# A change to a kernel

A Trainium2 kernel in raw Bass. Each change is traced through the code before it is run; then its result is given, and at the end why.

## The inputs

From the reference program:

~~~python
D_MODEL = 1024
BATCH = 1
SEQ = 512
DEPTH = 2
GRID_W = 64
CTX_LEN = 256
HEAD_DIM = 64
ROPE_BASE = 10000.0
EPS = 1e-6
NEG = -1e30
A_Q_HEADS = D_MODEL // (2 * HEAD_DIM)
A_KV_HEADS = 2
WINDOW = 128
BLOCK = 128
B_DV = 128
B_DK = 64
B_HEADS = D_MODEL // (2 * B_DV)
GATE_RANK = 16
GATE_TAU = 16.0
GLA_CHUNK = 64
C_HEADS = D_MODEL // HEAD_DIM
NA_ROWS = 8
NA_COLS = 16
NA_QCOLS = 16
NA_KCOLS = 32
D_FF = -(-8 * D_MODEL // (3 * 256)) * 256
A_Q = A_Q_HEADS * HEAD_DIM
A_KV = A_KV_HEADS * HEAD_DIM
B_QK = B_HEADS * B_DK
B_V = B_HEADS * B_DV
AB_SIZES = (A_Q, A_KV, A_KV, B_QK, B_QK, B_V, B_V, GATE_RANK, GATE_RANK)
AB_SPLITS = [int(s) for s in np.cumsum(AB_SIZES)[:-1]]
AB_IN = int(sum(AB_SIZES))
AB_OUT = A_Q + B_V
N_EVEN = (DEPTH + 1) // 2
N_ODD = DEPTH // 2
kernel_name = "hybrid_window_gla_natten_dit_block"
_drawn_inputs = setup_inputs
def setup_inputs(seed: int = 0) -> dict:
    key = jax.random.key(seed)
    ks = jax.random.split(key, 24)
    f32 = jnp.float32
    nrm = lambda k, shape, fan_in: jax.random.normal(k, shape, f32) * fan_in ** -0.5
    gain = lambda k, shape: 1.0 + 0.02 * jax.random.normal(k, shape, f32)
    return {
        "x": jax.random.normal(ks[0], (BATCH, SEQ, D_MODEL), f32),
        "c": jax.random.normal(ks[1], (BATCH, D_MODEL), f32),
        "ctx": jax.random.normal(ks[2], (BATCH, CTX_LEN, D_MODEL), f32),
        "c_ctx": jax.random.normal(ks[3], (D_MODEL,), f32),
        "w_mod": 0.5 * nrm(ks[4], (DEPTH, D_MODEL, 6 * D_MODEL), D_MODEL),
        "b_mod": 0.02 * jax.random.normal(ks[5], (DEPTH, 6 * D_MODEL), f32),
        "g_mix_pre": gain(ks[6], (DEPTH, D_MODEL)),
        "g_mix_post": gain(ks[7], (DEPTH, D_MODEL)),
        "g_ffn_pre": gain(ks[8], (DEPTH, D_MODEL)),
        "g_ffn_post": gain(ks[9], (DEPTH, D_MODEL)),
        "w_ffn_in": nrm(ks[10], (DEPTH, D_MODEL, 2 * D_FF), D_MODEL),
        "w_ffn_out": nrm(ks[11], (DEPTH, D_FF, D_MODEL), D_FF),
        "ab_w_in": nrm(ks[12], (N_EVEN, D_MODEL, AB_IN), D_MODEL),
        "ab_w_out": nrm(ks[13], (N_EVEN, AB_OUT, D_MODEL), AB_OUT),
        "a_sink": jax.random.normal(ks[14], (N_EVEN, A_Q_HEADS), f32),
        "gla_gate_f_w": nrm(ks[15], (N_EVEN, GATE_RANK, B_QK), GATE_RANK),
        "gla_gate_f_b": 0.1 * jax.random.normal(ks[16], (N_EVEN, B_QK), f32),
        "gla_gate_b_w": nrm(ks[17], (N_EVEN, GATE_RANK, B_QK), GATE_RANK),
        "gla_gate_b_b": 0.1 * jax.random.normal(ks[18], (N_EVEN, B_QK), f32),
        "gla_norm_g": gain(ks[19], (N_EVEN, B_V)),
        "na_w_in": nrm(ks[20], (N_ODD, D_MODEL, 3 * D_MODEL), D_MODEL),
        "na_w_out": nrm(ks[21], (N_ODD, D_MODEL, D_MODEL), D_MODEL),
        "na_rel_bias": 0.1 * jax.random.normal(ks[22], (N_ODD, C_HEADS, 2 * NA_ROWS - 1, 2 * NA_COLS - 1), f32),
    }
def setup_inputs(seed=0):
    import zlib
    import numpy as np
    out = dict(_drawn_inputs(seed))
    spreads = {}
    factors = {'g_mix_pre': 4.401,
     'g_mix_post': 7.03,
     'g_ffn_pre': 5.18,
     'g_ffn_post': 7.042,
     'a_sink': 64.0,
     'gla_gate_f_b': 5.285,
     'gla_gate_b_b': 6.475,
     'gla_norm_g': 8.0,
     'na_rel_bias': 8.0}
    for name, (base, spread) in spreads.items():
        noise = np.random.default_rng([zlib.crc32(name.encode()), seed]).standard_normal(out[name].shape)
        drawn = base * np.exp(spread * noise) if base else spread * noise
        out[name] = __import__('jax').numpy.asarray(drawn.astype(out[name].dtype))
    for name, factor in factors.items():
        out[name] = (out[name] * factor).astype(out[name].dtype)
    return out
~~~

## The kernel

This version passes the check below. Parts that the changes do not touch are left out, as marked.

~~~python
from contextlib import ExitStack
import numpy as np
import concourse.bass as bass
from concourse import mybir
F32, F32R, BF16 = mybir.dt.float32, mybir.dt.float32r, mybir.dt.bfloat16
ALU, ACT = mybir.AluOpType, mybir.ActivationFunctionType
AX = mybir.AxisListType.X
P = 128
D = 1024
KT = D // P
SEQ, CTX = 512, 256
LT, CT = SEQ // P, CTX // P
# ... lines 13 to 29 left out
RAW, RING = 3, 3
BIAS_ROW = 31
BIAS_HEAD = 15 * BIAS_ROW
BIAS_PAD = 16
BIAS_RUN = 7 * BIAS_ROW + 48
L_TILES, C_TILES = list(range(LT)), list(range(LT, NT))
# ... lines 36 to 39 left out
def constants():
# ... lines 41 to 55 left out
    for tile in range(LT):
        qc = 16 * tile + col(np.arange(P))
        cs = np.clip(qc - 8, 0, GRID - 16)[:, None]
        kc = np.concatenate([8 * first + col(np.arange(CH * n)) for first, n in near_runs(tile)])[None]
# ... lines 60 to 64 left out
def weight_units(a):
# ... lines 66 to 109 left out
    begin("qk1")
# ... lines 111 to 115 left out
    begin("v1C")
    for k in range(KT):
        tm(w, k, [(0, 2 * D, D)])
    rows("out1L", a["na_w_out"][0], range(KT))
# ... lines 120 to 126 left out
def projection_steps():
# ... lines 128 to 132 left out
    for at, names in {
# ... lines 134 to 138 left out
            (6, 1): (("ds", 10), ("scores", 0))}.items():
        steps.setdefault(at, []).extend(names)
    for t in range(NT):
        steps[7 + t, 0] = [("out", t)] + ([("scores", t + 1)] if t + 1 < NT else [])
# ... lines 143 to 167 left out
def key_runs(layer, t, x):
    if layer == 1:
        near, at = [], 2 * P * x
        for first, n in near_runs(t):
            near.append((at, CH * first, CH * n))
# ... lines 173 to 175 left out
    for at, u in enumerate(window_keys(t)):
        if runs and at * P % 512 and runs[-1][1] + runs[-1][2] == u * P and u != LT:
            runs[-1] = (runs[-1][0], runs[-1][1], runs[-1][2] + P)
        elif runs and at * P % 512 and u == LT + 1:
            runs[-1] = (runs[-1][0], runs[-1][1], runs[-1][2] + P)
        else:
            runs.append((at * P, u * P, P))
    return runs
def build(nc, a, out):
    units, start = weight_units(a)
    late_steps, late_loads = late_rows()
    n_units = len(units)
    landed_value, count = [], [0] * RAW
    for u, parts in enumerate(units):
        count[u % RAW] += 16 * len(parts)
        landed_value.append(count[u % RAW])
    def unit_width(u):
        return sum(width for layout, _, width, _ in units[u] if layout != "bottom") * {"fm": KT, "four": 4}.get(units[u][0][0], 1)
    def sp(name):
        return start[name]
    by_dve = [False] * n_units
    for name, n, step in (("fi0C", 2 * FT, 2), ("fo0C", FT, 1), ("v1C", KT, 1)):
# ... lines 198 to 203 stand in the diff
            return scope.enter_context(nc.sbuf_tensor(name, shape, dt))
        x_res = sb("x_res", [P, NT, D])
        h_hi = sb("h_hi", [P, KT, TOK], F32R)
        with ExitStack() as early:
            x_t = sb("x_t", [P, KT, TOK], scope=early)
        h_lo = sb("h_lo", [P, KT, TOK], F32R)
        w_raw = sb("w_raw", [P, RAW, UNIT])
        w_hi = sb("w_hi", [P, RING, UNIT], F32R)
        w_lo = sb("w_lo", [P, RING, UNIT], F32R)
        with ExitStack() as early:
            state = sb("state", [P, 11, 4, P], scope=early)
        with ExitStack() as early:
            sb("before", [P, D], scope=early)
            rel = sb("rel", [P, 2, 8, BIAS_RUN], scope=early)
            on1 = sb("on1", [P, 2 * P], scope=early)
        with ExitStack() as early:
            sb("before_r", [P, 5 * D], scope=early)
            r_tok = sb("r_tok", [P, NT, 2 * RANK], scope=early)
# ... lines 222 to 334 left out
        TM = [("v0", 6), ("out0L", 4), ("out0C", 2), (("fo0L", 0), 4), (("fo0L", 1), 4), ("fo0C", 2), ("v1L", 4),
              ("v1C", 2), ("out1L", 4), (("fo1L", 0), 4), (("fo1L", 1), 4)]
# ... lines 337 to 341 left out
        POST = {"out0L": 0, "out0C": 4, "fo0L": 6, "fo0C": 10, "out1L": 12, "fo1L": 16}
# ... lines 343 to 357 left out
        def low_ready(s):
            return (w_lo_dve if by_dve[s] else w_lo_done), low_no[s] + 1
# ... lines 360 to 399 left out
        def mod_load(eng, m):
# ... lines 401 to 405 left out
            elif mod_free(m):
# ... lines 407 to 429 left out
        def low_part(eng, u):
            width = unit_width(u)
            eng.wait_ge(w_hi_done, u + 1)
            if u >= RING:
                eng.wait_ge(w_used, u - RING + 1)
            eng.tensor_tensor(w_lo[:, u % RING, 0:width], w_raw[:, u % RAW, 0:width],
                              w_hi[:, u % RING, 0:width].bitcast(F32), ALU.subtract).then_inc(low_ready(u)[0], 1)
# ... lines 437 to 459 left out
        def rel_load(g, part=0):
            b, r = divmod(part, 8)
            p = 64 * b + 8 * r
            first = BIAS_PAD + (8 * g + 7) * BIAS_HEAD + (7 - r) * BIAS_ROW - 1 - 8 * b
            first = 2 * BIAS_PAD + 16 * BIAS_HEAD - 1 - (first + BIAS_RUN - 1)
            return rel[p:p + 8, g], bass.AP(a["rel_rev"].tensor, first, [[1, 8], [BIAS_HEAD, 8], [1, BIAS_RUN]])
        gb_after = [0, 6, 12, 16]
        gb_need = {"out0L": 1, "out0C": 1, "fo0L": 2, "fo0C": 2, "out1L": 3, "fo1L": 4}
        tm_name = {"out0L": "out0L", "out0C": "out0C", "fo0C": "fo0C", "out1L": "out1L"}
# ... lines 469 to 471 left out
        def post_place(name, i):
            return x_res[:, LT + i % 2, :] if name in ("out1L", "fo1L") else full[:].rearrange("p k n -> p (k n)")
# ... lines 474 to 482 left out
        def tm_bank(name, i):
            if name in (("fo0L", 0), ("fo1L", 0)):
                return (4, 6, 2, 0)[i]
            return {"out0L": (4, 6, 0, 2), "out0C": (4, 6), "v1L": (4, 6, 0, 2), "v1C": (4, 6)}.get(
# ... lines 487 to 507 left out
        def _(sync):
# ... lines 509 to 522 left out
            for u, parts in enumerate(units):
                if u in (sp("v0") + 1, sp("v0") + 2):
                    first = KT + 4 * (u - sp("v0") - 1)
                    for m in range(first, first + 4):
# ... lines 527 to 552 left out
                for layout, at, width, src in parts:
# ... lines 554 to 557 left out
                    elif layout == "four":
# ... lines 559 to 567 left out
        def _(pool):
# ... lines 569 to 574 left out
            def feed(s):
                while fed[0] <= s:
                    if not by_dve[fed[0]]:
                        low_part(pool, fed[0])
                    fed[0] += 1
# ... lines 580 to 608 left out
                    pre("ffn0L", 0)
                    feed(sp("out0C") + 1)
            feed(sp("out0C") + 2)
            for i in range(1, LT):
                pre("ffn0L", i)
                feed(sp("out0C") + i + 2)
            feed(sp(("fi0L", 0)) + RING - 1)
            for i in range(CT):
                post("out0C", i)
            for i in range(CT):
                pre("ffn0C", i)
            feed(sp("fi0C") + RING - 1)
            for j in range(2 * LT):
                if j == 0 or j % 2 and j < 2 * LT - 1:
                    post("fo0L", (j + 1) // 2)
                feed(sp("fi0C") + 2 * j + RING + 1)
                if j % 2:
                    pre("mix1", j // 2)
# ... lines 627 to 632 stand in the diff
            pool.wait_ge(w_used, sp("qk1"))
# ... lines 634 to 641 stand in the diff
                    if p:
                        pool.wait_ge(at_r, 2 * (PAIR0[1] + p - 1) + x + 1)
                    at = 0
                    for first, n in near_runs(t):
                        top = BIAS_RUN - 1 - 8 * (first - 2 * t + 2)
                        run = rel[:, g, 7 - (2 * f + x), top:top + 1]
                        run = bass.AP(run.tensor, run.offset, [list(run.ap[0]), [-8, n], [-BIAS_ROW, 8], [-1, 8]])
                        last = pool.tensor_tensor(split(bias_m[:, 4 * P * x + at:4 * P * x + at + CH * n]), run,
                                                  split(near_b[:, t, at:at + CH * n]), ALU.add)
                        at += CH * n
                    last.then_inc(at_b, 1)
                if p < 4:
                    if p == 0:
                        pool.wait_ge(pre_xs, PRE["mix1"] + NT)
                    pool.wait_ge(v_act, NT + LT)
                    u, rows = (2, 0, 3, 1)[p], slice(0, 64) if p % 2 == 0 else slice(64, P)
# ... lines 658 to 663 stand in the diff
                if i:
                    pre("ffn1L", i - 1)
                if i == 2:
                    post("out1L", 3)
            feed(sp(("fi1L", 0)))
            pre("ffn1L", 2)
            pre("ffn1L", 3)
            feed(sp(("fi1L", 0)) + 1)
            feed(sp(("fo1L", 1)) + FH - 1)
            for i in range(LT):
                post("fo1L", i)
        @block.scalar
        def _(act):
            fed = [0]
            junk_written = []
            def square(src, ssq, done, value, into=junk):
                if junk_written:
                    act.wait_ge(*junk_written.pop())
                act.activation(into[:, 0:src.shape[1]], src, ACT.Square, accum_out=ssq).then_inc(done, 1)
                junk_written.append((done, value))
            def feed(s):
                while fed[0] <= min(s, n_units - 1):
                    u = fed[0]
                    width = unit_width(u)
                    act.wait_ge(landed[u % RAW], landed_value[u])
                    if u >= RING:
                        act.wait_ge(w_used, u - RING + 1)
                    act.activation(w_hi[:, u % RING, 0:width], w_raw[:, u % RAW, 0:width],
                                   ACT.Copy).then_inc(w_hi_done, 1)
                    fed[0] += 1
# ... lines 694 to 740 left out
            def ffn_in(name, n_js, width, hooks=None, in_front=None):
                s, f0 = sp(name), FI[name]
                for j in range(n_js):
                    f = f0 + j
                    feed(s + 2 * j + RING - 1)
                    act.wait_ge(w_used, s + 2 * j + 1)
                    if f >= 2:
                        act.wait_ge(ff_full, f - 1)
                    act.activation(silu_g[:, f % 2, 0:width], ps(2 * (f % 2), 0, width), ACT.Silu)\
                        .then_inc(ff_silu, 1)
                    feed(s + 2 * j + RING)
                    if in_front and j in in_front:
                        in_front[j]()
                    act.wait_ge(ff_full, f + 1)
                    act.activation(hid_hi[:, j * width:(j + 1) * width], hid_f[:, f % 2, 0:width], ACT.Copy)\
                        .then_inc(ff_hi, 1)
                    feed(s + 2 * j + RING + 1)
                    if hooks and j in hooks:
# ... lines 759 to 765 stand in the diff
                    m = min(s_cols(layer, p), 4 * P)
                    act.wait_ge(at_ta, q0 + p + 1)
                    if p >= 2:
                        act.wait_ge(at_o, 2 * (q0 + p - 1))
                    act.activation(turned_probs(layer, p)[:, 0, 0:m], ps(4, 0, m), ACT.Copy).then_inc(at_ea, 1)
                    if s_cols(layer, p) > m:
                        act.wait_ge(at_t5, fifths(layer, p))
                        act.activation(turned_probs(layer, p)[:, :, m:m + P],
                                       ps(4, 0, 2 * P).rearrange("p (x n) -> p x n", x=2), ACT.Copy).then_inc(at_e5, 1)
                def softmax(p):
                    n, c = s_cols(layer, p), c0 + p // 2
                    act.wait_ge(at_m, q0 + p + 1)
                    for x in range(2):
                        head = 2 * (p % 2) + x
                        act.activation(prob[:, p % 2, x, 0:n], prob[:, p % 2, x, 0:n], ACT.Exp,
                                       bias=negm[:, c % 2, head:head + 1], scale=SCALE if layer == 0 else 1.0,
                                       accum_out=rowsum[:, c % 2, head:head + 1]).then_inc(at_p, 1)
                def inverse_rows(c):
                    act.wait_ge(at_rr, 4 * (c0 + c + 1))
                    if c0 + c:
                        act.wait_ge(at_lo, c0 + c)
                    act.activation(mixed_out(layer), ps(6 + (c0 + c) % 2, 2 * P, 4 * P), ACT.Copy).then_inc(at_rc, 1)
                def high(c):
                    t, g, f = pairs[2 * c]
                    src = mixed_out(layer).rearrange("p (f n) -> p f n", f=2)
                    act.wait_ge(at_on, c0 + c + 1)
                    if layer == 0:
                        act.activation(h_hi[:, f:f + 2, t * P:(t + 1) * P], src, ACT.Copy).then_inc(at_hi, 1)
                        return
                    for i in range(2):
                        dst, order = group_out(layer, t, g, f + i)
# ... lines 797 to 811 stand in the diff
                        act.activation(sm[:, c % 2, 1, :], sm[:, c % 2, 0, :], ACT.Exp).then_inc(at_sink, 1)
                    if p % 2 == 0 and p >= 4:
                        high(p // 2 - 2)
            act.dma_start(x_res[:, 0:LT, :], a["x"][0].rearrange("(t p) d -> p t d", p=P)).then_inc(x_in, 16)
            act.dma_start(x_res[:, LT:NT, :], a["ctx"][0].rearrange("(t p) d -> p t d", p=P)).then_inc(ctx_in, 16)
            act.wait_ge(gw_zero, 1)
            act.dma_start(gw[0:RANK, 0:BQK], a["gla_gate_f_w"][0]).then_inc(gw_in, 16)
            act.dma_start(gw[RANK:2 * RANK, BQK:], a["gla_gate_b_w"][0]).then_inc(gw_in, 16)
            act.dma_start(gw[2 * RANK:, 0:BQK], a["gla_gate_f_b"]).then_inc(gw_in, 16)
            act.dma_start(gw[2 * RANK:, BQK:], a["gla_gate_b_b"]).then_inc(gw_in, 16)
            act.wait_ge(par_done, 1)
            act.wait_ge(c_zero, 1)
            act.activation(c_pad[:, :, 0:2], par_col[:, 68:84].rearrange("p (v k) -> p k v", v=2), ACT.Silu)\
                .then_inc(c_done, 1)
            def take_turned(i):
                act.wait_ge(pre_tr, i + 1)
                act.activation(x_t[:, 0:4, i * P:(i + 1) * P],
                               ps(pre_bank("mix0", i), 0, 4 * P).rearrange("p (k n) -> p k n", k=4),
                               ACT.Copy).then_inc(pre_half, 1)
# ... lines 831 to 858 left out
            def in0_unit(i):
# ... lines 860 to 869 left out
                elif i < 4:
# ... lines 871 to 886 left out
            for i in range(13):
# ... lines 888 to 894 left out
                        act.activation(la[:, n, :], la[:, n, :], ACT.Ln, bias=one_col[:]).then_inc(gl_ln, 1)
                    mod_copy(3)
                if i == 2:
                    gla_decay(2)
                    gla_decay(3)
                    gla_decay(4)
                if i == 3:
                    mod_copy(4)
                for m in in0_later.get((i, 0), ()):
                    mod_load(act, m)
                if i >= 7:
                    gla_square(i - 7)
                in0_unit(i)
                if i == 1:
                    gla_decay(0)
                    gla_decay(1)
                if i == 2:
                    gla_decay(5)
# ... lines 913 to 919 stand in the diff
                if i == 2:
                    feed(sp("out0C") + 1)
                    pre_square("ffn0L", 0, L_TILES, (post_x, POST["out0L"] + 1))
            feed(sp("out0C") + 2)
            for i in range(1, LT):
                pre_square("ffn0L", i, L_TILES, (post_x, POST["out0L"] + i + 1))
                feed(sp("out0C") + i + 2)
            for i in range(LT):
                pre_high("ffn0L", i, L_TILES)
                feed(sp("out0C") + i + 6)
            feed(sp(("fi0L", 0)) + RING - 1)
            for i in range(CT):
                post_square("out0C", i, KT)
            for i in range(CT):
                pre_square("ffn0C", i, C_TILES, (post_x, POST["out0C"] + i + 1))
            ffn_in(("fi0L", 0), FH, SEQ,
                   {1: lambda: [pre_high("ffn0C", i, C_TILES) for i in range(CT)], 7: lambda: mod_copy(5),
                    9: lambda: gate_store(1), 10: lambda: mod_copy(6)})
            for n in range(6):
                feed(sp(("fo0L", 0)) + RING + n)
                for m in late_loads[("fo0L", 0), n]:
                    mod_load(act, m)
            feed(sp(("fi0L", 1)) + RING - 1)
            ffn_in(("fi0L", 1), FH, SEQ,
                   {1: lambda: mod_copy(7), 3: lambda: mod_copy(8), 5: lambda: gate_store(2), 6: lambda: mod_copy(9),
                    7: lambda: gate_load(act, 1), 10: lambda: mod_copy(10)})
            feed(sp("fi0C") + RING - 1)
            in_front = {max(2 * i - 1, 0): (lambda i=i: post_square("fo0L", i)) for i in range(LT)}
            hooks = {2 * i + 1: (lambda i=i: pre_square("mix1", i, L_TILES, (post_x, POST["fo0L"] + i + 1)))
                      for i in range(LT)}
            hooks |= {10 + 3 * i: (lambda i=i: pre_high("mix1", i, L_TILES)) for i in range(LT)}
            ffn_in("fi0C", FT, CTX, hooks, in_front)
# ... lines 952 to 960 stand in the diff
                act.wait_ge(w_used, s + 1)
                bank = qk_bank(i)
                if i == KT:
                    act.wait_ge(pre_lo, PRE["mix1"] + NT)
                if KT <= i < KT + 4:
                    for part in range(8 * (i - KT), 8 * (i - KT) + 8):
                        act.dma_start(*rel_load(part // 16, part % 16)).then_inc(rel_in, 16)
                if i < KT:
                    act.activation(c_q[:, i, :], ps(bank, 0, SEQ), ACT.Copy, scale=SCALE).then_inc(fe1_act, 1)
                    if i == 4:
                        for t in C_TILES:
                            pre_high("mix1", t, range(NT))
                    if i == 6:
                        gate_load(act, 2)
                else:
                    act.activation(c_k[:, i - KT, 0:SEQ], ps(bank, 0, SEQ), ACT.Copy)
                    act.activation(c_k[:, i - KT, SEQ:], ps(bank + 1, 0, CTX), ACT.Copy).then_inc(fe1_act, 1)
            def layer1_values(name, tiles):
# ... lines 979 to 989 stand in the diff
                if i:
                    pre_square("ffn1L", i - 1, L_TILES, (post_x, POST["out1L"] + i))
            pre_high("ffn1L", 0, L_TILES, whole=False)
            feed(sp(("fi1L", 0)))
            post_square("out1L", 3, KT)
            pre_square("ffn1L", 2, L_TILES, (post_x, POST["out1L"] + 3))
            pre_round("ffn1L", 0, L_TILES)
            pre_high("ffn1L", 1, L_TILES, whole=False)
            pre_square("ffn1L", 3, L_TILES, (post_x, POST["out1L"] + 4))
            pre_round("ffn1L", 1, L_TILES)
            feed(sp(("fi1L", 0)) + 1)
            pre_high("ffn1L", 2, L_TILES, whole=False)
            pre_high("ffn1L", 3, L_TILES, whole=False)
            pre_round("ffn1L", 2, L_TILES)
            pre_round("ffn1L", 3, L_TILES)
            ffn_in(("fi1L", 0), FH, SEQ, {6: lambda: mod_copy(11), 8: lambda: gate_store(3),
                                          10: lambda: gate_load(act, 3)})
            feed(sp(("fi1L", 1)) + RING - 1)
# ... lines 1008 to 1012 left out
        def _(dve):
# ... lines 1014 to 1102 left out
            def feed(s):
                while fed[0] <= s:
                    if by_dve[fed[0]]:
                        low_part(dve, fed[0])
                    fed[0] += 1
            def ffn_in(name, n_js, width, hooks=None):
                s, f0 = sp(name), FI[name]
                for j in range(n_js):
# ... lines 1111 to 1124 left out
                    if by_dve[s + 1]:
                        feed(s + 2 * j + 2 + RING)
            def attention(layer):
# ... lines 1128 to 1199 left out
                n_pairs = len(pairs)
                for p in range(n_pairs + 4):
                    if p < n_pairs:
# ... lines 1203 to 1205 left out
                    if p % 2 == 0 and 2 <= p <= n_pairs:
                        inverse(p // 2 - 1)
                    if 1 <= p <= n_pairs:
                        evacuate(p - 1)
                    if p % 2 == 0 and p >= 4 and p // 2 - 2 < n_pairs // 2:
# ... lines 1211 to 1414 left out
            attention(0)
# ... lines 1416 to 1422 left out
            for i in range(CT):
                pre_scale("ffn0C", i, C_TILES)
            ffn_in(("fi0L", 0), FH, SEQ, {1: lambda: pre_rest("ffn0C", C_TILES, scaled=2),
# ... lines 1426 to 1434 left out
                    feed(sp("fi0C") + 1)
            feed(sp("fi0C") + RING)
            mix1 = range(NT)
            hooks = {2 * i: (lambda i=i: post_norm("fo0L", i, i)) for i in range(LT)}
            hooks |= {5: lambda: pre_scale("mix1", 0, mix1), 7: lambda: pre_scale("mix1", 1, mix1),
                      3: lambda: modulation(10)}
            for i in range(LT):
                hooks[10 + 3 * i] = lambda i=i: pre_modulate("mix1", i, mix1)
                hooks[11 + 3 * i] = lambda i=i: (pre_scale("mix1", i + 2, mix1) if i + 2 < LT else None,
                                                 pre_low("mix1", i, mix1))
            ffn_in("fi0C", FT, CTX, hooks)
            feed(sp("fo0C") + FT - 1)
            for i in range(CT):
                post_norm("fo0C", i, LT + i, FT)
            for i in range(LT, NT):
                pre_scale("mix1", i, mix1)
            for i in range(LT, NT):
                pre_modulate("mix1", i, mix1)
# ... lines 1453 to 1458 stand in the diff
                    pre_scale("ffn1L", i - 1, L_TILES)
            pre_modulate("ffn1L", 0, L_TILES)
            post_norm("out1L", 3, 3, KT)
            pre_low("ffn1L", 0, L_TILES)
            pre_modulate("ffn1L", 1, L_TILES)
            pre_scale("ffn1L", 2, L_TILES)
            pre_scale("ffn1L", 3, L_TILES)
            pre_low("ffn1L", 1, L_TILES)
            pre_modulate("ffn1L", 2, L_TILES)
            pre_modulate("ffn1L", 3, L_TILES)
            pre_low("ffn1L", 2, L_TILES)
            pre_low("ffn1L", 3, L_TILES)
            ffn_in(("fi1L", 0), FH, SEQ, {7: lambda: modulation(11)})
            take_half(("fo1L", 0), FH)
            ffn_in(("fi1L", 1), FH, SEQ)
            for i in range(LT):
                add_half(("fo1L", 1), "fo1L", i, FH)
                if i:
# ... lines 1477 to 1479 left out
        def _(pe):
# ... lines 1481 to 1490 left out
            def product3(s, sta, mov, outs, first, last, done=None):
                order = [("hi", "hi"), ("hi", "lo"), ("lo", "hi")]
                for n, (x, y) in enumerate(order):
                    for o in outs:
                        mm = pe.matmul(o[0], sta(x, o), mov(y, o), start=first and n == 0, stop=last and n == 2)
                return mm
            def fm_unit(s, outs, done=True, middle=None):
                split_ready(s)
                w = {"hi": w_hi[:, s % RING], "lo": w_lo[:, s % RING]}
# ... lines 1500 to 1507 left out
            def tm_product(name, n_units, act, tiles, where, ready=None, before=None, after=None, tail=0,
                           between=None, first_order=None):
                s0 = sp(name)
                def one(k, i, t, last):
                    s = s0 + k
                    w = {"hi": w_hi[:, s % RING], "lo": w_lo[:, s % RING]}
# ... lines 1514 to 1520 left out
                    elif k == n_units - 1:
                        mm.then_inc(tm_done, 1)
                for k in range(n_units - tail):
# ... lines 1524 to 1531 left out
                    if after:
                        after(k)
                for i, t in enumerate(tiles) if tail else ():
                    for k in range(n_units - tail, n_units):
# ... lines 1536 to 1609 left out
                                bank = 2 * (f % 2) + up
                                if half == 0:
                                    claim(bank)
                                at, n = half * width // 2, width // 2
                                fm_unit(s + up, [(ps(bank, at, at + n), col0 + at, n)], half == 1)
                                read_by((bank,), (ff_full, f + 1) if up else (ff_silu, f + 1))
                        continue
                    for up in range(2):
                        bank = 2 * (f % 2) + up
                        claim(bank)
                        fm_unit(s + 2 * j + up, [(ps(bank, 0, width), col0, width)])
                        read_by((bank,), (ff_full, f + 1) if up else (ff_silu, f + 1))
                    if hooks and j in hooks:
                        hooks[j]()
            def ffn_out(name, fi, n_units, tiles, width, base, tail=0):
                f0 = FI[fi]
                hid = {"hi": hid_hi, "lo": hid_lo}
                tm_product(name, n_units,
# ... lines 1628 to 1634 stand in the diff
                    t, g, f = pairs[p]
                    n = s_cols(layer, p)
                    banks = [[scores_bank(layer, p, x) + i for i in range(-(-n // 512))] for x in range(2)]
                    claim(*banks[0], *banks[1])
                    if layer == 0 and p < 4:
                        pe.wait_ge(rope_done, f + 2)
                    runs = [key_runs(layer, t, x) for x in range(2)]
                    for i in range(len(runs[0])):
                        for x in range(2):
                            rows = slice(64 * x, 64 * x + 64)
                            if layer == 0:
                                q, kk = a_q[rows, f, t * P:(t + 1) * P], a_k[rows]
                            else:
                                q, kk = c_q[rows, 4 * g + f, t * P:(t + 1) * P], c_k[rows, 4 * g + f]
                            at, col, width = runs[x][i]
                            mm = pe.matmul(ps(scores_bank(layer, p, x), at, at + width), q, kk[:, col:col + width],
                                           start=at % 512 == 0, stop=i == len(runs[x]) - 1, skip_group_check=True)
                            if i == len(runs[x]) - 1:
                                mm.then_inc((at_sa, at_sb)[x], 1)
                    for x in range(2):
                        read_by(banks[x], (at_r, 2 * (q0 + p) + x + 1))
# ... lines 1656 to 1696 left out
                        pe.wait_ge(at_e5, fifths(layer, p))
                    n = s_cols(layer, p) // P
                    for j in range(n):
                        for x in range(2):
                            mm = pe.matmul(ps(bank, at, at + P, 64 * x, 64 * x + 64), value_tile(p, x, j),
                                           turned_probs(layer, p)[:, x, j * P:(j + 1) * P], start=j == 0,
                                           stop=j == n - 1, skip_group_check=True)
                            if j == n - 1:
                                mm.then_inc(at_o, 1)
                def norms(c):
                    bank = 6 + (c0 + c) % 2
                    pe.wait_ge(at_rinv, c0 + c + 1)
                    for i in range(2):
                        for x in range(2):
                            r = sm[:, (c0 + c) % 2, 3, 2 * i + x:2 * i + x + 1]
                            mm = pe.matmul(ps(bank, (2 + i) * P, (3 + i) * P, 64 * x, 64 * x + 64),
                                           bass.AP(r.tensor, r.offset, [list(r.ap[0]), [0, 64]]), ident[:],
                                           start=True, stop=True, skip_group_check=True)
# ... lines 1715 to 1724 stand in the diff
                    if p >= 2:
                        values(p - 2)
                        if p % 2 == 1:
                            norms(p // 2 - 1)
            pe.wait_ge(par_in, 16 * 9)
            pe.wait_ge(ident_in, 16)
            pe.transpose(ps(6, 0, 96), par_rows[0:96, 0, :], ident[0:96, 0:96]).then_inc(par_turned, 1)
            pe.transpose(ps(7, 0, 84), par_rows[0:84, 1, :], ident[0:84, 0:84]).then_inc(par_turned, 1)
            read_by((6, 7), (par_done, 1))
            pe.wait_ge(c_done, 1)
            def keep_busy(bank, n):
                for _ in range(n):
                    pe.matmul(ps(bank, 0, 256), ident[:], x_res[:, 0, 0:256], start=True, stop=True, skip_group_check=True)
            for m in range(KT):
                modulation_rows([m])
                if 1 <= m <= NT:
                    pre_turn("mix0", [m - 1])
            claim(7)
# ... lines 1743 to 1745 left out
            def v0_part(k, unit, at, width, first, done, place):
                pe.wait_ge(*(x_lo, k + 1) if k < KT - 1 else (pre_lo, NT))
                split_ready(unit)
                w = {"hi": w_hi[:, unit % RING], "lo": w_lo[:, unit % RING]}
                for t in range(NT):
                    if first and k == 0:
                        claim(t)
                    for x, y in (("hi", "hi"), ("hi", "lo"), ("lo", "hi")):
                        mm = pe.matmul(place(t), h_act(x, k, t), w[y][:, at:at + width],
                                       start=k == 0 and (x, y) == ("hi", "hi") and (first or t in (0, 3)),
                                       stop=k == KT - 1 and x == "lo", skip_group_check=True)
                    if first and k == KT - 1 and t < NT - 1:
# ... lines 1758 to 1857 left out
                for h in range(4):
                    mm = pe.transpose(ps(4, h * P, (h + 1) * P), gla_on[:, t % 2, h * P:(h + 1) * P], ident[:])
                mm.then_inc(gl_f, 1)
                read_by((4,), (gl_full, t + 1))
            gla = {"z": gla_z, "cum": gla_cum, "kt": gla_keys, "ds": gla_change, "scores": gla_scores, "out": gla_out,
                   "turn": gla_turn, "rows": modulation_rows, "columns": modulation_columns}
            def in0_step(i, half):
                for name, x in in0_steps.get((i, half), ()):
                    gla[name](x)
            gla_z(0)
            gla_z(1)
            for i in range(13):
                bl = 2 * (i % 2)
                claim(bl, bl + 1)
                fm_unit(sp("in0") + i, [(ps(bl, 0, SEQ), 0, SEQ), (ps(bl + 1, 0, CTX), SEQ, CTX)],
                        middle=lambda: in0_step(i, 0))
                read_by((bl, bl + 1), (fe_act, i + 1), *([(fe_dve, i - 7)] if i >= 8 else []))
                in0_step(i, 1)
# ... lines 1876 to 1882 stand in the diff
                       first_order=(2, 3, 0, 1))
            pe.wait_ge(at_lo, CHUNK0[1])
            for i in range(LT):
                b = tm_bank("out0L", i)
                read_by((b, b + 1), (post_n, POST["out0L"] + i + 1))
            tm_product("out0C", KT, h_act, C_TILES, two_halves("out0C"), before=lambda i: claim(4 + 2 * i, 5 + 2 * i),
                       after=lambda k: pre_turn("ffn0L", [OUT0_TURNS[k]]) if k in OUT0_TURNS else None)
            for i in range(CT):
                read_by((4 + 2 * i, 5 + 2 * i), (post_n, POST["out0C"] + i + 1))
            ffn_in(("fi0L", 0), FH, 0, SEQ, {1: lambda: pre_turn("ffn0C", range(CT)),
                                             7: lambda: modulation_sum(5), 8: lambda: modulation_columns(5),
                                             9: lambda: gate_turn(1), 10: lambda: modulation_sum(6)},
                   "ffn0L")
            ffn_out(("fo0L", 0), ("fi0L", 0), FH, L_TILES, SEQ, 0, tail=2)
            for i in range(LT):
                b = tm_bank(("fo0L", 0), i)
                read_by((b, b + 1), (half_done, i + 1))
            ffn_in(("fi0L", 1), FH, 0, SEQ, {0: lambda: modulation_columns(6), 1: lambda: modulation_sum(7),
# ... lines 1901 to 1904 left out
            ffn_out(("fo0L", 1), ("fi0L", 1), FH, L_TILES, SEQ, 0, tail=2)
# ... lines 1906 to 1911 left out
            ffn_out("fo0C", "fi0C", FT, C_TILES, CTX, LT)
            for i in range(CT):
                read_by((2 * i, 2 * i + 1), (post_n, POST["fo0C"] + i + 1))
            pe.wait_ge(pre_lo, PRE["mix1"] + LT)
            for i in range(16):
                bank = qk_bank(i)
                if i < KT:
                    claim(bank)
                    outs = [(ps(bank, 0, SEQ), 0, SEQ)]
                else:
                    claim(bank, bank + 1)
                    pe.wait_ge(pre_lo, PRE["mix1"] + NT)
                    outs = [(ps(bank, 0, SEQ), 0, SEQ), (ps(bank + 1, 0, CTX), SEQ, CTX)]
                fm_unit(sp("qk1") + i, outs)
                read_by((bank,) if i < KT else (bank, bank + 1), (fe1_act, i + 1))
                if i == 3:
                    pre_turn("mix1", C_TILES)
            tm_product("v1L", KT, h_act, L_TILES, two_halves("v1L"), before=claim_tile("v1L"))
            for i in range(LT):
# ... lines 1931 to 1942 stand in the diff
                    pre_turn("ffn1L", [0])
            tm_product("out1L", KT, h_act, L_TILES, two_halves("out1L"), tail=RING, before=claim_tile("out1L"),
                       ready=lambda k: pe.wait_ge(at_lo, CHUNK0[1] + 8 * (k // 4) + 7 + k % 4 // 2),
                       between=out1_between)
            for i in range(1, LT):
                read_by((2 * i, 2 * i + 1), (post_n, POST["out1L"] + i + 1))
            for i in range(1, LT):
                claim(2 * i, 2 * i + 1)
                keep_busy(2 * i, 5)
                pre_turn("ffn1L", [i])
            ffn_in(("fi1L", 0), FH, 0, SEQ, {6: lambda: modulation_sum(11), 7: lambda: modulation_columns(11),
                                             8: lambda: gate_turn(3)}, "ffn1L")
            ffn_out(("fo1L", 0), ("fi1L", 0), FH, L_TILES, SEQ, 0, tail=2)
            for i in range(LT):
                b = tm_bank(("fo1L", 0), i)
                read_by((b, b + 1), (half_done, LT + i + 1))
            ffn_in(("fi1L", 1), FH, 0, SEQ)
            ffn_out(("fo1L", 1), ("fi1L", 1), FH, L_TILES, SEQ, 0, tail=RING)
# ... lines 1961 to 1976 left out
~~~

## The check

Each version is built for the chip and then run in the instruction-level simulator with its race detector on. The run must end, and the outputs must be finite and agree with the reference within bounds. A version can fail by a data race, a semaphore race, a deadlock, NaN or inf, wrong values, a read of memory that it has not written, or a refusal by the build. The simulator fills memory that was never written with NaN and refuses most reads of bytes that still belong to an earlier tile.

## Change 1, to the kernel above

~~~diff
--- before.py
+++ after.py
@@ -198,6 +198,7 @@
         for u in range(sp(name) + step - 1, sp(name) + n, step):
             by_dve[u] = True
     by_dve[sp("v0")] = True
+    by_dve[sp("out1L") + KT - 1] = True
     low_no = [sum(x == by_dve[u] for x in by_dve[:u]) for u in range(n_units)]
     with ExitStack() as ctx:
         def sb(name, shape, dt=F32, scope=ctx):
@@ -627,6 +628,7 @@
             feed(sp("qk1") + 1)
             for i in range(CT):
                 post("fo0C", i)
+            feed(sp("qk1") + RING - 1)
             for i in range(CT):
                 pre("mix1", LT + i)
             feed(sp("v1C") + KT - 1)
@@ -634,8 +636,6 @@
             pool.memset(bias_m[:, 2 * P:4 * P], 0.0)
             split = lambda x: x.rearrange("p (b r c) -> p b r c", r=8, c=8)
             for p, (t, g, f) in enumerate(PAIRS[1]):
-                if p % 2 == 0 and 0 < p <= 2 * RING:
-                    feed(sp("out1L") + p // 2 - 1)
                 if p == 0:
                     pool.wait_ge(rel_in, 16 * 32)
                 for x in range(2):
@@ -658,6 +658,8 @@
                     pool.wait_ge(at_b, 2 * (p + 1))
                     pool.tensor_copy(v_mix[rows, p // 2, :], c_v[rows, u, :]).then_inc(v_mixed, 1)
                     pool.wait_ge(v_mixed, p + 1)
+                if p % 2 == 0 and 0 < p <= 2 * RING:
+                    feed(sp("out1L") + p // 2 - 1)
             feed(sp("out1L") + 7)
             for i in range(3):
                 post("out1L", i)
@@ -759,7 +761,7 @@
                         hooks[j]()
                     for m in late_loads.get((name, j), ()):
                         mod_load(act, m)
-            def attention(layer, meanwhile):
+            def attention(layer, early, meanwhile):
                 pairs, q0, c0 = PAIRS[layer], PAIR0[layer], CHUNK0[layer]
                 prob = (prob0, prob1)[layer]
                 def evacuate(p):
@@ -797,15 +799,18 @@
                         last = act.activation(dst(h_hi), order(src[:, i]), ACT.Copy)
                     last.then_inc(at_hi, 1)
                 n_pairs = len(pairs)
+                for p in range(early):
+                    softmax(p)
+                meanwhile()
                 for p in range(n_pairs + 3):
                     if 1 <= p <= n_pairs:
                         evacuate(p - 1)
                     if p % 2 == 0 and p >= 4:
                         inverse_rows(p // 2 - 2)
-                    if p < n_pairs:
+                    if early <= p < n_pairs:
                         softmax(p)
-                    if p == 0:
-                        meanwhile()
+                    if layer == 1 and p % 2 == 0 and 0 < p <= 2 * RING:
+                        feed(sp("out1L") + p // 2 - 1)
                     if p % 2 == 1 and p < n_pairs and layer == 0:
                         c = c0 + p // 2
                         act.wait_ge(at_shift, c + 1)
@@ -913,7 +918,7 @@
                 for m in in0_later.get((i, 1), ()):
                     mod_load(act, m)
             gate_store(0)
-            attention(0, lambda: None)
+            attention(0, 1, lambda: None)
             feed(sp("out0C"))
             for i in range(LT):
                 post_square("out0L", i, KT)
@@ -952,9 +957,9 @@
             feed(sp("qk1") + 1)
             for i in range(CT):
                 post_square("fo0C", i, FT)
+            feed(sp("qk1") + RING - 1)
             for i in range(CT):
                 pre_square("mix1", LT + i, range(NT), (post_x, POST["fo0C"] + i + 1))
-            feed(sp("qk1") + RING - 1)
             for i in range(16):
                 s = sp("qk1") + i
                 feed(s + RING - 1)
@@ -979,11 +984,10 @@
                 for i, t in enumerate(tiles):
                     wait_tm(act, name, i, KT)
                     act.activation(c_v[:, t, :], ps(tm_bank(name, i), 0, D), ACT.Copy).then_inc(v_act, 1)
-                feed(sp(name) + KT + RING - 1)
             feed(sp("v1C") + 1)
             layer1_values("v1L", L_TILES)
             feed(sp("v1C") + 7)
-            attention(1, lambda: layer1_values("v1C", C_TILES))
+            attention(1, 2, lambda: layer1_values("v1C", C_TILES))
             feed(sp("out1L") + 7)
             for i in range(3):
                 post_square("out1L", i, KT)
@@ -1453,6 +1457,7 @@
                 pre_low("mix1", i, mix1)
             feed(sp("v1C") + KT - 1)
             attention(1)
+            feed(sp("out1L") + KT - 1)
             for i in range(3):
                 post_norm("out1L", i, i, KT)
                 if i:
@@ -1628,7 +1633,7 @@
                            lambda x, k, t: hid[x][:, k * width + (t - base) * P:k * width + (t - base + 1) * P],
                            tiles, two_halves(name), ready=lambda k: pe.wait_ge(ff_lo, f0 + k + 1), before=claim_tile(name),
                            tail=tail)
-            def attention(layer, start):
+            def attention(layer, early, start):
                 pairs, q0, c0 = PAIRS[layer], PAIR0[layer], CHUNK0[layer]
                 prob = (prob0, prob1)[layer]
                 def scores(p):
@@ -1715,10 +1720,9 @@
                             mm.then_inc(at_rr, 1)
                     read_by((bank,), (at_on, c0 + c + 1))
                 n_pairs = len(pairs)
+                start(scores)
                 for p in range(n_pairs + 2):
-                    if p == 0:
-                        start(lambda: scores(0))
-                    elif p < n_pairs:
+                    if early <= p < n_pairs:
                         scores(p)
                     if 1 <= p <= n_pairs:
                         turns(p - 1)
@@ -1876,7 +1880,7 @@
             gate_turn(0)
             claim(7)
             keep_busy(7, 6)
-            attention(0, lambda first: first())
+            attention(0, 1, lambda scores: scores(0))
             pe.wait_ge(gl_lo, NT)
             pe.wait_ge(at_lo, 2 * LT)
             tm_product("out0L", KT, h_act, L_TILES, two_halves("out0L"), before=claim_tile("out0L"), tail=2,
@@ -1931,12 +1935,12 @@
                 b = tm_bank("v1L", i)
                 read_by((b, b + 1), (v_act, NT + i + 1))
             pe.wait_ge(fe1_act, 16)
-            def context_values(first_scores):
+            def context_values(scores):
                 tm_product("v1C", KT, h_act, C_TILES, two_halves("v1C"), before=claim_tile("v1C"),
-                           after=lambda k: first_scores() if k == 5 else None)
+                           after=lambda k: scores(k - 4) if 4 <= k < 6 else None, tail=2)
                 for i in range(CT):
                     read_by((4 + 2 * i, 5 + 2 * i), (v_act, NT + LT + i + 1))
-            attention(1, context_values)
+            attention(1, 2, context_values)
             def out1_between(i, k):
                 if (i, k) == (LT - 1, KT - RING):
                     read_by((0, 1), (post_n, POST["out1L"] + 1))
~~~

### Trace

1. Hunks in order.
- `by_dve[out1L+7] = True`: the low part of that unit moves to VectorE, and `low_no` is recounted.
- Pool: adds `feed(qk1+2)` between `post("fo0C")` and `pre("mix1")`. The three feeds of out1L+0..2 move behind the bias body of p = 2, 4, 6.
- ACT attention gains `early`, runs those softmaxes and then `meanwhile()` before its loop, and feeds out1L+0..2 at p = 2, 4, 6. Layer 0 passes 1.
- ACT: `feed(qk1+2)` moves ahead of the `pre_square` calls. `layer1_values` loses its feed. Layer 1 passes 2.
- DVE: adds `feed(out1L+7)` after `attention(1)`.
- PE attention: `start(scores)` moves before the loop. v1C gets `tail=2` and runs scores(0), scores(1) after k = 4, 5, where previously only scores(0) ran, at k = 5.

2. Layer 0 equivalence. PE runs `start(scores)`, which is scores(0); then p=0 does nothing and p=1 runs scores(1), turns(0), as before. ACT runs softmax(0), an empty `meanwhile`, then evacuate(0), softmax(1) at p=1. The new feed is guarded by `layer == 1`. Both calls on PE and both on ACT carry the new argument. DVE's `attention(layer)` keeps its own signature. Layer 0 is unchanged.

3. Are scores issued exactly once in layer 1? With KT = 8 and tail 2, the main loop is k = 0..5 and calls `after(k)`. The test `4 <= k < 6` gives scores(0) and scores(1). The loop then has `early <= p`, so scores(2) comes first at p=2. All pairs are covered, each once.

4. Does tail=2 break completion counts of v1C? The tail order is tile 0: k=6,7; tile 1: k=6,7. The visible branch `elif k == n_units - 1: mm.then_inc(tm_done, 1)` fires on tile 0's k=7. The preceding branch is left out; `last` presumably carries the `w_used` increment for the last tile. Each (unit, tile) is still visited once, so totals stay equal. w_used for unit 6 now rises at tile 1's k=6, after tile 0 has used both units, so no slot is released early. out0L takes tail=2 with the same `wait_tm(…, KT)` form. The body of `one` is not printed, which leaves a little doubt.

5. Can PE block in scores(1) with v1C unfinished? v1C uses banks 4,5 and 6,7 (`(4, 6)`, 1024 columns each). Attention transposes go to banks 4 and 5 (ACT reads `ps(4, 0, m)`) and outputs to 6 and 7. `scores_bank` is not printed. In the old order scores(1) was issued ahead of turns(0), with later scores ahead of the values in banks 6 and 7, which points to banks 0..3. Those were v1L tiles 2 and 3, released by `(v_act, NT + i + 1)`, which ACT signals before attention. If pair 1 shares pair 0's banks, the claim waits for at_r of pair 0, that is, for DVE to take pair 0.

6. Can DVE take pair 0 at that point? DVE first runs `feed(v1C+7)`. `low_part` waits w_used ≥ v1C+7-3+1 = v1C+5, that is, k=0..4 complete. PE has issued these before scores(0), and nothing in scores(0) can hold back their completion. w_hi_done ≥ v1C+8 comes from ACT's `feed(v1C+7)`, which stands before attention and needs the same w_used. Pool must give at_b for pair 0: it waits rel_in 512, whose DMAs ACT issues in the qk loop (32 parts), then writes the bias. Its v_act ≥ NT+LT wait is met by v1L alone. For pair 1 Pool waits at_r of pair 0 only. There is no cycle.

7. ACT's softmax(1) now comes before the v1C evacuation. It waits at_m ≥ q0+2. DVE's p=1 trip has its `if p < n_pairs` lines (1203-1205, unseen) before `evacuate(p - 1)`. If these produce at_m, pair 1 is ready without turns(0). Turns(0) needs bank 4, claimed through v_act NT+LT+1 from the context evacuation, which follows softmax(1). So the chain is PE scores(1) → DVE p=1 front → ACT softmax(1) → ACT v1C values → PE turns(0) → DVE evacuate(0). The order is acyclic as printed. PE's tail needs lows 6 and 7, which DVE made before attention.

8. Does writing pair 1's probabilities early hit live bytes? `prob[:, p % 2]` slot 1 differs from slot 0, which softmax(0) and turns(0) use. negm and rowsum use head 2, 3 of the same chunk slot, columns apart from heads 0, 1. v1C in flight reads h_hi, h_lo, w_hi and w_lo; slot 0 of the same prob tensor was already being written during v1C. The allocation lines are left out, so an alias for slot 1 cannot be ruled out, but nothing printed suggests one. The first `high`, which overwrites h_hi, is at p=4, after ACT has waited for both v1C tiles in `meanwhile`.

9. Feeds during attention(1). Pool at p=2 writes bias for pair 2, increments at_b twice, then runs low_part(out1L+0): w_hi_done ≥ out1L+1, w_used ≥ v1C+6. ACT at p=2 runs evacuate(1), softmax(2), then the feed. Softmax(2) needs bias 2, which Pool has already given. Had Pool kept the feed ahead of the body, it would have waited on a hi part behind softmax(2), which needs that bias: the move is what avoids a deadlock. At p=4 and p=6 units +1 and +2 follow the same pattern, with w_used up to out1L, all of v1C. ACT's feed never waits for Pool's current low part; landing of out1L+2 needs the loader past v1C+7's low, made by DVE earlier.

10. The removed ACT feed after v1L went to v1L+10, and `feed(v1C+7)` follows directly. The one after v1C went to out1L+2, now reached by p=6. PE first wants out1L+0 after attention, so every hi has a producer before use.

11. Low part of out1L+7. Pool's feed skips it and advances; `low_ready` gives w_lo_dve with the recomputed count. DVE's pointer stands after v1C+7, so `feed(out1L+7)` passes 0..6 and makes only +7, waiting w_hi_done ≥ out1L+8 and w_used ≥ out1L+5. PE's out1L has tail=3, so units 0..4 finish in the main loop and release it; the tail then waits for +7. Their `ready` needs at_lo, which DVE completes inside attention(1). ACT's `feed(out1L+7)` needs the same five units. Pool's +5 and +6 need at most w_used out1L+4. The slot's previous reader is unit +4, covered by w_used; the next writer, +10, waits for out1L+8. Operands are SBUF subtracts of the same kind DVE already does for v1C. The loader's wait is unprinted, though `low_ready` is general.

12. The qk1 feed. Pool's `feed(qk1+2)` waits w_used ≥ qk1, all of fo0C, and w_hi_done ≥ qk1+3. ACT now makes this hi before `pre_square("mix1", LT+i)`, which waits for DVE's post_x; Pool has already run `post` for both tiles before the feed. Pool's post depends on ACT's post_square, which is ahead of the new feed on ACT. fo0C's last low is odd-indexed and made by DVE in `feed(fo0C+FT-1)`, before its post_norm; the even ones precede on Pool. Both engines moved consistently. Had only Pool moved, ACT would have waited for post_x from posts already done, also fine.

13. Weighing: no printed line yields a fault. The riskiest access is DVE's early write of pair 1 into prob slot 1, together with scores(1) between v1C's units; `claim(*banks[0], *banks[1])` and the `p % 2` slot close it as far as the text shows. A hang through softmax(1) is closed by DVE's front lines standing before `evacuate(p - 1)`. The remaining risk lies in unprinted lines: scores_bank, aliasing, and the increments in `one`. The forecast is a pass.

Verdict before the run: it passes the check (chance of passing: 84 in 100).

### Result

The version passed the check. It also gave the right result on a Trainium2 chip.

## Why change 1 passed

A near version deadlocked:

~~~text
DeadlockException: Deadlock detected!
simulate(): machine quiescent with 11 timeline(s) still parked — deadlock:
  Core 0: ACT waits for DVE, DVE waits for PL, PL waits for ACT.
  Core 0: ACT is stuck at I-3774 (Activation, kernel.py:782): at_m (Sem194) is 26 and must be >= 27. DVE I-6327 (TensorScalarPtr, kernel.py:1157) would add 1, but comes 5 instructions after I-6322, where DVE is stuck; 29 more instructions would add to it.
  Core 0: DVE is stuck at I-6322 (CustomDveAnt, kernel.py:1149): at_b (Sem188) is 4 and must be >= 5. PL I-1604 (TensorTensor, kernel.py:651) would add 1, but comes 2 instructions after I-1601, where PL is stuck; 59 more instructions would add to it.
[cut]
~~~

From that version to this one:

~~~diff
--- before.py
+++ after.py
@@ -637,6 +637,4 @@
             split = lambda x: x.rearrange("p (b r c) -> p b r c", r=8, c=8)
             for p, (t, g, f) in enumerate(PAIRS[1]):
-                if p % 2 == 0 and 0 < p <= 2 * RING:
-                    feed(sp("out1L") + p // 2 - 1)
                 if p == 0:
                     pool.wait_ge(rel_in, 16 * 32)
@@ -661,4 +659,6 @@
                     pool.tensor_copy(v_mix[rows, p // 2, :], c_v[rows, u, :]).then_inc(v_mixed, 1)
                     pool.wait_ge(v_mixed, p + 1)
+                if p % 2 == 0 and 0 < p <= 2 * RING:
+                    feed(sp("out1L") + p // 2 - 1)
             feed(sp("out1L") + 7)
             for i in range(3):
~~~

The easiest place to break is Pool's first `out1L` feed in layer 1. ACT now makes that high part at p = 2, after `softmax(2)`. Before the change, `feed(sp(name) + KT + RING - 1)` in `layer1_values` had made units 0 to 2 during the p = 0 trip, which protected Pool's old feed ahead of the bias body.

With that line gone, a Pool feed placed first waits in `low_part` at `eng.wait_ge(w_hi_done, u + 1)` before it writes the bias of pair 2. The near version shows the cycle:
- ACT waits for at_m 27 with 26 reached, which is `q0 + p + 1` for p = 2 with q0 = 24.
- DVE waits for at_b 5 with 4 reached, so the biases of pairs 0 and 1 are done and the first half of pair 2 is missing.
- PL is stuck at I-1601, ahead of the bias add I-1604, and waits for ACT. The message is cut before naming PL's semaphore; likely it is `w_hi_done`.

Here the feed stands after the body. Both at_b increments of pair 2 precede the wait, DVE can go on, `softmax(2)` runs, and ACT reaches its own feed. The same order holds at p = 4 and 6. The rule comes from the code's waits, and the message confirms the cycle.

The trace in hindsight. Step 9 decided it: it named the near version's cycle and the move that avoids it. Step 12 is false in "the even ones precede on Pool": `("fo0C", FT, 1)` marks every fo0C unit for DVE, so Pool makes none of those low parts. Its conclusion stands, since `feed(sp("fo0C") + FT - 1)` still precedes DVE's `post_norm`. Steps 4, 5, 7, 8 and 11 leaned on left-out lines: the increments in `one`, `scores_bank`, DVE's front lines, a possible alias of the prob slots, and the loader's wait. The pass settles these for the simulator. The chip run gave the right result, but a single result does not prove the absence of a chip race.

To carry over. When a producer's feed on one in-order engine is moved behind work that needs another engine's output, check that the other engine emits that output before it waits for the feed, at the first trip where the two meet.
